# A change to a kernel

A Trainium2 kernel in Tile. Each change is traced through the code before it is run; then its result is given, and at the end why.

## The inputs

From the reference program:

~~~python
D_MODEL = 1024
BATCH = 1
SEQ = 256
DEPTH = 2
GRID_W = 64
CTX_LEN = 256
N_MIXERS = 3
N_CONV_LAYERS = (DEPTH + 2) // N_MIXERS
N_RET_LAYERS = (DEPTH + 1) // N_MIXERS
N_ATT_LAYERS = DEPTH // N_MIXERS
CONV_WIDTH = 31
RET_HEADS = 4
RET_QK_DIM = D_MODEL // RET_HEADS
RET_V_DIM = 2 * D_MODEL // RET_HEADS
RET_CHUNK = 128
ATT_Q_HEADS = 16
ATT_KV_HEADS = 4
ATT_HEAD_DIM = 64
ATT_WINDOW = 128
ATT_BLOCK = 128
FFN_HIDDEN = -(-8 * D_MODEL // (3 * 256)) * 256
ROPE_BASE = 10000.0
NORM_EPS = 1e-6
NEG_INF = -1e30
kernel_name = 'hybrid_conv_retention_swa_dit'
_drawn_inputs = setup_inputs
def setup_inputs(seed: int = 0) -> dict:
    key = jax.random.key(seed)
    ks = iter(jax.random.split(key, 32))
    nrm = lambda shape, scale: jax.random.normal(next(ks), shape, jnp.float32) * scale
    D = D_MODEL
    ret_proj = 2 * RET_HEADS * RET_QK_DIM + 2 * RET_HEADS * RET_V_DIM
    att_proj = (ATT_Q_HEADS + 2 * ATT_KV_HEADS) * ATT_HEAD_DIM
    gam = 1.0 - np.exp(np.linspace(np.log(1.0 / 32), np.log(1.0 / 512), RET_HEADS))
    dec_logit = jnp.asarray(np.log(gam / (1.0 - gam)), jnp.float32)
    return {
        'x': nrm((BATCH, SEQ, D), 1.0),
        'c': nrm((BATCH, D), 1.0),
        'ctx': nrm((BATCH, CTX_LEN, D), 1.0),
        'c_ctx': nrm((D,), 1.0),
        'ada_w': nrm((DEPTH, D, 6 * D), 0.5 * D ** -0.5),
        'ada_b': nrm((DEPTH, 6 * D), 0.01),
        'norm_mix': 1.0 + nrm((DEPTH, D), 0.02),
        'norm_ffn': 1.0 + nrm((DEPTH, D), 0.02),
        'conv_w1': nrm((N_CONV_LAYERS, D, 2 * D), D ** -0.5),
        'conv_b1': nrm((N_CONV_LAYERS, 2 * D), 0.01),
        'conv_dw': nrm((N_CONV_LAYERS, CONV_WIDTH, D), CONV_WIDTH ** -0.5),
        'conv_dw_b': nrm((N_CONV_LAYERS, D), 0.01),
        'conv_norm': 1.0 + nrm((N_CONV_LAYERS, D), 0.02),
        'conv_w2': nrm((N_CONV_LAYERS, D, D), D ** -0.5),
        'ret_w_in': nrm((N_RET_LAYERS, D, ret_proj), D ** -0.5),
        'ret_decay_f': dec_logit[None] + nrm((N_RET_LAYERS, RET_HEADS), 0.1),
        'ret_decay_b': dec_logit[None] + nrm((N_RET_LAYERS, RET_HEADS), 0.1),
        'ret_w_out': nrm((N_RET_LAYERS, RET_HEADS * RET_V_DIM, D), (RET_HEADS * RET_V_DIM) ** -0.5),
        'att_w_qkv': nrm((N_ATT_LAYERS, D, att_proj), D ** -0.5),
        'att_q_norm': 1.0 + nrm((N_ATT_LAYERS, ATT_HEAD_DIM), 0.02),
        'att_k_norm': 1.0 + nrm((N_ATT_LAYERS, ATT_HEAD_DIM), 0.02),
        'att_sink': nrm((N_ATT_LAYERS, ATT_Q_HEADS), 0.5),
        'att_w_o': nrm((N_ATT_LAYERS, ATT_Q_HEADS * ATT_HEAD_DIM, D), (ATT_Q_HEADS * ATT_HEAD_DIM) ** -0.5),
        'ffn_w_gu': nrm((DEPTH, D, 2 * FFN_HIDDEN), D ** -0.5),
        'ffn_w_down': nrm((DEPTH, FFN_HIDDEN, D), FFN_HIDDEN ** -0.5),
    }
def setup_inputs(seed=0):
    import zlib
    import numpy as np
    out = dict(_drawn_inputs(seed))
    spreads = {}
    factors = {'ada_b': 3.517,
     'norm_mix': 6.812,
     'norm_ffn': 6.538,
     'conv_b1': 8.0,
     'conv_dw_b': 8.0,
     'conv_norm': 8.0}
    for name, (base, spread) in spreads.items():
        noise = np.random.default_rng([zlib.crc32(name.encode()), seed]).standard_normal(out[name].shape)
        drawn = base * np.exp(spread * noise) if base else spread * noise
        out[name] = jnp.asarray(drawn.astype(out[name].dtype))
    for name, factor in factors.items():
        out[name] = (out[name] * factor).astype(out[name].dtype)
    return out
~~~

## The kernel

This version passes the check below. Parts that the changes do not touch are left out, as marked.

~~~python
from contextlib import ExitStack
import numpy as np
import concourse.bass as bass
from concourse import mybir
from concourse._compat import with_exitstack
F32 = mybir.dt.float32
F32R = mybir.dt.float32r
I32 = mybir.dt.int32
AF = mybir.ActivationFunctionType
ALU = mybir.AluOpType
PSUM = bass.MemoryType.PSUM
P = 128
D = 1024
KC = D // P
# ... lines 15 to 22 left out
EPS = 1e-6
# ... lines 24 to 26 left out
for _n, _w in (("cT", 16), ("ab", 96), ("ng", 32), ("b1", 16), ("dw", KC * TAPS), ("dwb", 8),
               ("cn", 8), ("dec", 8)):
# ... lines 29 to 32 left out
ADA_PAIRS = [(f, 8 + f) for f in range(8)]
ADA_PAIRS += [(16 + 2 * i, 17 + 2 * i) for i in range(4)]
ADA_PAIRS += [(24 + f, 32 + f) for f in range(8)]
ADA_ROWS = (5, 7)
ADA_PE = [i for i in range(20) if i not in ADA_ROWS]
# ... lines 38 to 40 left out
GROUPS = [4, 4, 4, 4, 4, 4, 4, 4]
POOL = [6, 6, 6, 6, 6, 6, 6, 5]
MAXG = 4
GLU_DVE = (7,)
LO_AT = 5
W1_AHEAD = 3
LO_DVE = (2, 3, 4, 5, 6, 7)
MEAN_AT = 3
Z4 = 2
WSPLIT = 4
# ... lines 51 to 59 stand in the diff
HD1 = 3
QK_POOL = (0, 1)
CTX1_AT = ((1, 1), (1, 2), (1, 3))
PIN_SPLIT = 1
V_POOL = 1
FFN_AT = (3, 3, 4, 2, 2)
LOAD_PIN = 2
ADAT_PIN = 1
OUT_W = 256
T3_W2 = (3, 4, 6, 7)
T3_DN = (2, 3, 4, 5)
@with_exitstack
def trunk_kernel(ctx: ExitStack, tc, x_in, ctx_in, cond, small, consts, rope, dist, ada, adas, adat,
                 w1a, w1b, dwd, w2, gu0, dn0, dn0l, wqk, wv, wg, wo, gu1, dn1, out):
    nc = tc.nc
    cp = ctx.enter_context(tc.tile_pool(name="cp", bufs=1))
    wp = ctx.enter_context(tc.tile_pool(name="wp", bufs=3))
    pA = ctx.enter_context(tc.tile_pool(name="pA", bufs=1))
    sp = ctx.enter_context(tc.tile_pool(name="sp", bufs=2))
    ps = ctx.enter_context(tc.tile_pool(name="ps", bufs=1, space=PSUM))
    cvs = ExitStack()
    cv = cvs.enter_context(tc.tile_pool(name="cv", bufs=1))
    def acc(name):
        return ps.tile([P, 512], F32, tag="acc", name=name, bufs=6)
    def aux(name):
        return ps.tile([P, 512], F32, tag="aux", name=name, bufs=2)
    pin = tc.keep_in_program_order
# ... lines 87 to 89 left out
    nc.scalar.activation(tabl, one, AF.Silu)
    junk0 = cv.tile([P, 4, 2 * YW], F32, tag="z4", name="junk0", bufs=Z4).rearrange("p q t -> p (q t)")
# ... lines 92 to 99 left out
    mean32 = cst[:, 258:290]
    sel2 = cst[:, 290:292]
# ... lines 102 to 105 left out
    def load_tokens(src, t0):
        for t in range(2):
            nc.sync.dma_start(res[:, t0 + t, :], src[t * P:(t + 1) * P, :])
    crow0 = cv.tile([P, 4, 2 * YW], F32, tag="z4", name="crow0", bufs=Z4)
    crow0 = crow0.rearrange("p q t -> p (q t)")[:, 0:2 * D]
    pcs = [acc(f"crow{q}") for q in range(4)]
    for q in range(4):
        for j in range(4):
            pin(nc.tensor.matmul(pcs[q][32 * j:32 * j + 32, :], one[0:1, :].to_broadcast([1, 32]),
# ... lines 115 to 122 left out
    def load(src, n=2048, name="w", also=lambda i: None):
        raw = wp.tile([P, 2048], F32, tag="raw", name="raw_" + name)
        also(nc.sync.dma_start(raw[:, :n], src))
        return raw
    def split_hi(raw, n, name, also=lambda i: None):
        out_ = []
        for c in range(0, n, 1024):
            m = min(1024, n - c)
            hi = wp.tile([P, 1024], F32R, tag="wh", name="wh_" + name, bufs=WSPLIT)
            lo = wp.tile([P, 1024], F32R, tag="wl", name="wl_" + name, bufs=WSPLIT)
            also(nc.scalar.activation(hi[:, :m], raw[:, c:c + m], AF.Copy))
            out_.append((hi, lo))
        return out_
    def split_lo(raw, n, parts, eng=None, also=lambda i: None):
        for i, (hi, lo) in enumerate(parts):
            c = 1024 * i
            m = min(1024, n - c)
            also((eng or nc.vector).tensor_tensor(lo[:, :m], raw[:, c:c + m], hi[:, :m].bitcast(F32), op=ALU.subtract))
    def weights(src, n=2048, name="w", also=lambda i: None, eng=None, order=lambda i: None):
        raw = load(src, n, name, order)
# ... lines 143 to 145 left out
    def weights_into(hi, lo, src, name, also=lambda i: None):
        raw = load(src, 2048, name)
        parts = [(hi[:, c:c + 1024], lo[:, c:c + 1024]) for c in (0, 1024)]
        for i, (a, b) in enumerate(parts):
            also(nc.scalar.activation(a, raw[:, 1024 * i:1024 * i + 1024], AF.Copy))
        split_lo(raw, 2048, parts, nc.gpsimd, also)
        return parts
    def kview(ws, width):
        per_ = 1024 // width
        def at(k, c=slice(0, None)):
            w = ws[k // per_]
            o = (k % per_) * width
            stop = width if c.stop is None else c.stop
            return w[0][:, o + c.start:o + stop], w[1][:, o + c.start:o + stop]
        return at
    def mm3(o, a, b, first, last, also=lambda i: None):
        also(nc.tensor.matmul(o, a[0], b[0], start=first, stop=False))
        also(nc.tensor.matmul(o, a[0], b[1], start=False, stop=False))
        also(nc.tensor.matmul(o, a[1], b[0], start=False, stop=last))
    def rsqrt(a, y, n, also=lambda i: None):
        nh = sp.tile([P, n], F32, tag="rs_h", name="rs_h")
        tt = sp.tile([P, n], F32, tag="rs_t", name="rs_t")
        also(nc.vector.tensor_scalar(y.bitcast(I32), a.bitcast(I32), -0.5, 1597463007.0, op0=ALU.mult, op1=ALU.add))
        also(nc.vector.tensor_scalar(nh, a, -0.5, None, op0=ALU.mult))
        for _ in range(3):
            for i in range(n):
                yi, ti = y[:, i:i + 1], tt[:, i:i + 1]
                also(nc.vector.tensor_scalar(ti, yi, yi, nh[:, i:i + 1], op0=ALU.mult, op1=ALU.mult))
            for i in range(n):
                yi, ti = y[:, i:i + 1], tt[:, i:i + 1]
                also(nc.vector.tensor_scalar(yi, ti, 1.5, yi, op0=ALU.add, op1=ALU.mult))
    def halves(t):
        return [t[:, 1024 * hf:1024 * hf + 1024].rearrange("p (k c) -> p k c", c=256) for hf in range(2)]
    def ada_load(i, also=lambda i: None):
        if i in ADA_K4:
            raw = [sp.tile([P, 1024], F32, tag="k4", name=f"raw_ada{i}", bufs=K4) for _ in range(2)]
            for hf in range(2):
                also(nc.sync.dma_start(raw[hf], ada[ADA_PE.index(i), :, 1024 * hf:1024 * hf + 1024]))
        else:
            r = load(ada[ADA_PE.index(i)], name=f"ada{i}", also=also)
            raw = [r[:, 0:1024], r[:, 1024:2048]]
        return [r.rearrange("p (k c) -> p k c", c=256) for r in raw]
    def ada_sums(i, raw=None, get=aux, also=lambda i: None):
        raw = ada_load(i) if raw is None else raw
        pa = get(f"ada{i}")
# ... lines 191 to 195 left out
    def ada_rows(i, pa, also=lambda i: None):
        sb = sp.tile([P, 256], F32, tag="adasb", name="adasb", bufs=3)
        also(nc.scalar.activation(sb, pa[:, 0:256], AF.Copy))
        return sb
    def ada_cols(i, pa, sb, also=lambda i: None):
# ... lines 201 to 203 left out
    def ada_mods(i, pa, also=lambda i: None):
# ... lines 205 to 208 left out
    def ada_block(i, raw=None):
# ... lines 210 to 222 left out
    def gate_to_rows(l, j, also=lambda i: None):
        c = 16 if j == 0 else 40
        pt = aux(f"gr{l}{j}")
        cs = sp.tile([P, 2, KC], F32, tag="gcs", name="gcs")
        also(nc.scalar.activation(cs, mods[l][:, c:c + KC, :].rearrange("p c s -> p s c"), AF.Copy))
        also(nc.tensor.transpose(pt[0:16, 0:P], cs.rearrange("p s c -> p (s c)"), ident))
        sb = sp.tile([16, P], F32, tag="grow", name="grow")
        also(nc.scalar.activation(sb, pt[0:16, 0:P], AF.Copy))
        d = dr.tile([2, D], F32, name=f"grd{l}{j}")
        also(nc.sync.dma_start(d.rearrange("s (c p) -> (s c) p", p=P), sb))
        gate_rows[l, j] = d
    def gate_bc(l, j, s, also=lambda i: None):
        g = sp.tile([P, D], F32, tag="k4", name=f"gate{l}{j}{s}", bufs=K4)
        also(nc.sync.dma_start(g, gate_rows[l, j][s:s + 1, :].to_broadcast([P, D])))
        return g
    def normed(tiles, xt=None, also=lambda i: None):
# ... lines 239 to 252 left out
        return (pool.tile([P, KC, 512], F32R, tag="ah", name="ah_" + name),
                pool.tile([P, KC, 512], F32R, tag="al", name="al_" + name))
    def t2(name):
        return sp.tile([P, 512], F32, tag="t2", name=name, bufs=T2)
    def split_to(hi, lo, t, also=lambda i: None, eng=None):
        also(nc.vector.tensor_copy(hi, t))
        also((eng or nc.vector).tensor_tensor(lo, t, hi.bitcast(F32), op=ALU.subtract))
    def norm(l, j, s, tiles, h, c0):
        norm_T(l, j, s, normed(tiles), h, c0)
    def norm_T(l, j, s, xs, h, c0, also=lambda i: None):
        for _ in norm_parts(l, j, s, xs, h, c0, also):
            pass
    def norm_parts(l, j, s, xs, h, c0, also=lambda i: None, also_split=lambda i: None):
        w = P * len(xs)
        fb = 512 // w
        for f0 in range(0, KC, fb):
            pt = aux(f"tr{l}{j}{s}").rearrange("p (f t) -> p f t", f=fb)
            for fi in range(fb):
                for i, xn in enumerate(xs):
                    also(nc.tensor.transpose(pt[:, fi, P * i:P * i + P], xn[:, P * (f0 + fi):P * (f0 + fi + 1)], ident))
            for fi in range(fb):
                A, B = mod_AB(l, j, f0 + fi, s)
                nc.scalar.activation(pt[:, fi, :], pt[:, fi, :], AF.Identity, scale=A, bias=B)
            split_to(h[0][:, f0:f0 + fb, c0:c0 + w], h[1][:, f0:f0 + fb, c0:c0 + w], pt, also_split)
            yield
    def residual(t, n, pacc, gate, also=lambda i: None, c=None, w=512):
        c = 512 * n if c is None else c
        sl, o = slice(c, c + w), c - 512 * n
        g = pacc[:, o:o + w]
        also(nc.vector.tensor_tensor(g, g, gate[:, sl], op=ALU.mult))
        also(nc.vector.tensor_tensor(res[:, t, sl], g, res[:, t, sl], op=ALU.add))
    h = new_act(pA, "h0")
    load_tokens(ctx_in, 2)
    xn4 = cv.tile([P, 4, D], F32, tag="big", name="xn4")
    w1r, w1br, ada0 = {}, {}, {}
    def start_load_ada(i):
        if i in ADA_ROWS:
            ada0[i] = [sp.tile([P, D], F32, tag="k4", name=f"raw_ada{i}", bufs=K4) for _ in range(2)]
            for c in range(2):
                pin(nc.sync.dma_start(ada0[i][c], adas[ADA_ROWS.index(i), :, D * c:D * c + D]))
        else:
            ada0[i] = ada_load(i, pin)
# ... lines 295 to 297 left out
    def w1_load(ch):
        if K_PAIRS <= ch < KC and ch not in w1br:
            w1br[ch] = load(w1b[ch - K_PAIRS], name=f"w1b{ch}", also=pin)
    def start_rows(f):
        for c in range(2):
            for s in range(2):
                pin(nc.vector.scalar_tensor_tensor(junk0[:, 0:D], ada0[f][c], 1.0, crow0[:, D * s:D * s + D],
                                                   op0=ALU.mult, op1=ALU.mult,
# ... lines 306 to 309 left out
        bias = ab[:, 0, c0:c1 + 1:c1 - c0].unsqueeze(2).to_broadcast([P, 2, 2])
        pin(nc.vector.tensor_tensor(m, m, bias, op=ALU.add))
# ... lines 312 to 315 left out
    cn = smc("cn")
    w1a_w = {}
    def start_products(f, p, g):
        wh, wl = w1a_w.get(f)
        c = slice(256 * p + 128 * g, 256 * p + 128 * g + 128)
        mm3(pa0[p][g], (wh[:, c], wl[:, c]), (h[0][:, f, :], h[1][:, f, :]), f == 0, f == KC - 1, pin)
    ada_mid0, tr0 = {}, {}
    def start_sums(f):
        if f < KC and f not in ADA_ROWS:
            pa = ada_sums(f, ada0.pop(f), acc, pin)
# ... lines 326 to 329 left out
    def start_T(f):
        tr0[f] = aux("tr_start")
# ... lines 332 to 340 left out
    def start_h(f):
        pt = tr0.pop(f)
        pin(mod_scale(0, 0, f, f + 1))
        for s in range(2):
            A, B = mod_AB(0, 0, f, s)
            pin(nc.scalar.activation(pt[:, TOK * s:TOK * s + TOK], pt[:, TOK * s:TOK * s + TOK], AF.Identity,
                                     scale=A, bias=B))
        split_to(h[0][:, f, :], h[1][:, f, :], pt, pin)
# ... lines 349 to 351 left out
    def piece(n):
        for _ in range(min(n, len(rows))):
            next(gens[rows.pop(0)])
# ... lines 355 to 358 left out
    start_loads("a0 w0 a1 w1 a5 a2 w2")
    pin(nc.sync.dma_start(sm[:, SMALL_1:], small[:, SMALL_1:]))
    xs = normed([0, 1], xn4[:, 0:2, :], pin)
    pin(nc.scalar.activation(csil[:, :, 0:2], smc("cT").rearrange("p (k c) -> p k c", c=2), AF.Silu))
    xs += normed([2, 3], xn4[:, 2:4, :], pin)
    for q in range(4):
        pin(nc.scalar.activation(crow0[:, 512 * q:512 * q + 512], pcs[q], AF.Silu))
# ... lines 366 to 370 left out
    pa0 = [(acc(f"a{p}"), acc(f"g{p}")) for p in range(K_PAIRS)]
# ... lines 372 to 385 left out
    yc = cv.tile([P, KC, 512], F32, tag="big", name="yc")
    def glu_gate(ch, pg):
        sg = cv.tile([P, 512], F32, tag="sg", name="sg", bufs=1)
        pin(nc.scalar.activation(sg, pg, AF.Sigmoid, bias=b1[:, KC + ch:KC + ch + 1]))
        return sg.rearrange("p (s t) -> p s t", s=2)
    def glu(ch, pa, sg):
        y = cv.tile([P, 2, YW], F32, tag="y", name="y", bufs=4)
        nc.gpsimd.memset(y[:, :, 0:PAD], 0.0)
        nc.gpsimd.memset(y[:, :, PAD + TOK:], 0.0)
        yv = y[:, :, PAD:PAD + TOK]
        av = pa.rearrange("p (s t) -> p s t", s=2)
        if ch in GLU_DVE:
            pin(nc.vector.scalar_tensor_tensor(yv, av, b1[:, ch:ch + 1], sg, op0=ALU.add, op1=ALU.mult))
        else:
# ... lines 400 to 418 stand in the diff
        for g in range(n):
            z4, dg = zd
            for q in range(4):
                m = z4[:, q, :].rearrange("p (s t) -> p s t", s=2)[:, :, 4 * g:4 * g + TOK]
                pin(nc.tensor.matmul(cb[32 * q:32 * q + 32, :], dg[:, g, q, :], m,
                                     start=(g == 0), stop=(g == n - 1)))
        return cb
    def tap(ch, y, j):
        return y[:, :, j:j + TOK], dw[:, ch, j:j + 1]
    def dwconv_pool(ch, y, negm0):
        pacc = cv.tile([P, 2, TOK], F32, tag="pacc", name="pacc", bufs=PACC)
        a, w = tap(ch, y, TAPS - 1)
        pin(nc.scalar.activation(pacc, a, AF.Identity, scale=w, bias=dwb[:, ch:ch + 1]))
        for j in range(TAPS - POOL[ch], TAPS - 1):
            a, w = tap(ch, y, j)
            pr = cv.tile([P, 2, TOK], F32, tag="pr", name="pr", bufs=3)
            pin(nc.scalar.activation(pr, a, AF.Copy, scale=w))
            pin(nc.gpsimd.tensor_tensor(pacc, pacc, pr, op=ALU.add))
            if j == TAPS - POOL[ch] + 1:
                yield pacc
        if negm0 is not None:
            pin(nc.gpsimd.tensor_tensor(pacc, pacc, negm0.rearrange("p (s t) -> p s t", s=2), op=ALU.add))
        yield pacc
    def dwconv_dve(ch, y, la, j0=0, j1=TAPS):
        cacc = la.rearrange("p (s t) -> p s t", s=2)
        b = 4 * GROUPS[ch]
        e = TAPS - POOL[ch]
        for j in range(max(b, j0), min(e, j1)):
            a, w = tap(ch, y, j)
            if j == b:
                pin(nc.vector.tensor_scalar(cacc, a, w, None, op0=ALU.mult))
            else:
                pin(nc.vector.scalar_tensor_tensor(cacc, a, w, cacc, op0=ALU.mult, op1=ALU.add))
    ada_raws = {}
    ada_mid = {}
    def begin(i):
        ada_mid[i] = ada_sums(i, ada_raws.pop(i), aux if i in ADA_AUX else acc, pin)
    def evict(i):
        ada_mid[i] = ada_mid[i], ada_rows(i, ada_mid[i], pin)
    def cols(i):
        ada_cols(i, *ada_mid[i], pin)
    def finish(i):
        ada_mods(i, ada_mid.pop(i)[0], pin)
    pst = aux("stats")
    sqs = {}
    def square(ch):
        sqs[ch] = cv.tile([P, 512], F32, tag="sq", name="sq", bufs=2)
        pin(nc.scalar.activation(sqs[ch], yc[:, ch, :], AF.Square))
# ... lines 467 to 473 stand in the diff
        for k in range(KC):
            mm3(dst, w(k, c), (h[0][:, k, :], h[1][:, k, :]), k == 0, k == KC - 1, pin)
    def provisional_mean():
        pm = aux("mean0")
        pin(nc.tensor.matmul(pm, neg_mean0, yc[:, 0, :], start=True, stop=True))
        negm0 = t2("negm0")
        pin(nc.scalar.activation(negm0, pm, AF.Copy))
        return negm0
    def centre(c):
        pin(nc.gpsimd.tensor_tensor(yc[:, c, :], yc[:, c, :], negm0, op=ALU.add))
    w2r = {}
    w2p = {}
    def split_w2(n, i, eng=None, also=lambda i: None):
        raw = w2r[n, i]
        w2p[n, i] = split_hi(raw, 2048, f"w2_{n}{i}", also)
        split_lo(raw, 2048, w2p[n, i], eng, also)
# ... lines 490 to 493 left out
        raw = w1br[ch]
        w1w[ch] = (raw, split_hi(raw, 2048, f"w1b{ch}", pin))
    def w1_lo(ch):
        raw, parts = w1w[ch]
        split_lo(raw, 2048, parts, nc.vector if ch in LO_DVE else nc.gpsimd, pin)
        w1w[ch] = kview(parts, 256)
# ... lines 500 to 507 left out
    def dve_taps(ch, j0, j1):
        if ch not in laccs:
            laccs[ch] = acc(f"lacc{ch}")
        dwconv_dve(ch, ys[ch], laccs[ch], j0, j1)
    def total(ch):
        o = yc[:, ch, :].rearrange("p (s t) -> p s t", s=2)
        pin(nc.vector.tensor_tensor(o, paccs.pop(ch), laccs.pop(ch).rearrange("p (s t) -> p s t", s=2), op=ALU.add))
        pin(nc.vector.tensor_tensor(o, o, cbs.pop(ch).rearrange("p (s t) -> p s t", s=2), op=ALU.add))
    sgs = [glu_gate(p, pa0[p][1]) if p == 0 else None for p in range(K_PAIRS)]
    for step in range(KC):
        d = step - 1
        c = max(step - 2, 0) if step > 1 else None
        if d >= 0:
            pool_taps(d)
        if step < K_PAIRS:
            pa, pg = pa0[step]
            sg = sgs[step] or glu_gate(step, pg)
        else:
            if step == 3:
                pg, pa = acc(f"g{step}"), acc(f"a{step}")
            else:
# ... lines 529 to 537 stand in the diff
            pair_half(step, 0, pa, w1w.pop(step))
        if step == 2:
            cbs[c] = dwconv_pe(c, zs4.pop(c))
        if step == MEAN_AT:
            negm0 = provisional_mean()
        if step < KC - 1:
            ys[step] = glu(step, pa, sg)
            if step == 0:
                w1_hi(K_PAIRS + 1)
            if step:
                w1_load(step + W1_AHEAD)
            if step > 1 and step + 2 < KC:
                w1_hi(step + 2)
            zs4[step] = bounce_in(step, bounce_out(step, ys[step]))
        if step == 3:
            for i in (8, 9):
                ada_raws[i] = ada_load(i, pin)
        if step == KC - 3:
            ada_raws[10] = ada_load(10, pin)
            w2r[0, 0] = load(w2[0, 0], name="w2_00", also=pin)
            ada_raws[11] = ada_load(11, pin)
        if d >= 0:
            cut = 4 * GROUPS[d] + LO_AT
            dve_taps(d, 0, cut)
            nxt = step + 1 if step > 1 else K_PAIRS + 1
            if K_PAIRS + 1 <= nxt < KC and nxt not in lo_done:
                w1_lo(nxt)
                lo_done.add(nxt)
            if step > 2:
                total(c)
            dve_taps(d, cut, TAPS)
            if step == 2:
                total(c)
# ... lines 571 to 580 stand in the diff
            pin(nc.scalar.activation(tabl, one, AF.Silu))
            zs4[step] = bounce_in(step, bounce_out(step, ys[step]))
    c, d = KC - 2, KC - 1
    begin(8)
    taps = dwconv_pool(d, ys[d], negm0)
    next(taps)
    evict(8)
    cbs[c] = dwconv_pe(c, zs4.pop(c))
    for paccs[d] in taps:
        pass
    cut = 4 * GROUPS[d] + LO_AT
# ... lines 592 to 684 stand in the diff
        zts[ch] = t2("zt")
        pin(nc.vector.tensor_tensor(zts[ch], yc[:, ch, :], prs, op=ALU.mult))
    pz = [acc(f"zs{i}") for i in range(2)]
    z_norm(0)
    for ch in range(KC):
# ... lines 690 to 709 stand in the diff
    for s in range(2):
        pin(nc.sync.dma_start(crow[:, s, :], cond[0:1, D * s:D * s + D].to_broadcast([P, D])))
        nc.scalar.activation(crow[:, s, :], crow[:, s, :], AF.Silu)
    junk = ad.tile([P, D], F32, name="junk")
    def ada_next(i):
        l, c0 = (0, 40 + 2 * i) if i < 4 else (1, 2 * (i - 4))
        raw = ad.tile([P, 2048], F32, tag="rawt", name=f"raw_adat{i}", bufs=2)
        (pin if i < ADAT_PIN else lambda i: None)(nc.sync.dma_start(raw, adat[i]))
        raw = raw.rearrange("p (c k) -> p c k", c=2)
        both = l == 0 or c0 < 2 * KC
        for c in range(2):
            for s in range(2 if both else 1):
                pin(nc.vector.scalar_tensor_tensor(junk, raw[:, c, :], 1.0, crow[:, s, :], op0=ALU.mult, op1=ALU.mult,
                                                   accum_out=mods[l][:, c0 + c, s:s + 1]))
        for s in range(2 if both else 1):
            m = mods[l][:, c0:c0 + 2, s]
            pin(nc.vector.tensor_tensor(m, m, ab[:, l, c0:c0 + 2], op=ALU.add))
    adr = list(range(28))
# ... lines 728 to 753 stand in the diff
                x0 = normed([0, 1], None, pin)
            if n and t == 3:
                if k == 0:
                    parts = norm_parts(0, 1, 0, x0, h, 0, pin)
                if k in T3_W2:
                    next(parts)
    x1 = normed([2, 3], None, pin)
    nc.gpsimd.memset(mods[1], 0.0)
    gates = None
    def gu_products(j, w, pa, pb, c0, c1, parts=None):
        for g, dst in enumerate((pa, pb)):
            c = slice(128 * g, 128 * g + 128)
            for k in range(KC):
                mm3(dst[:, c0:c1], w(k, c), (h[0][:, k, c0:c1], h[1][:, k, c0:c1]), k == 0, k == KC - 1,
# ... lines 768 to 772 left out
    for gi, (j0, gn) in enumerate(groups):
        hid = new_act(pA, f"hid{gi}")
        for j in range(j0, j0 + gn):
            if j > 1:
                fill_rows(-(-len(adr) // max(1, 20 - j)))
            w = kview(weights(gu0[j], name=f"gu0_{j}", eng=nc.gpsimd if j in GU_POOL else None, order=pin if j < LOAD_PIN else lambda i: None), 256)
            pa, pb = acc(f"fa{j}"), acc(f"fb{j}")
# ... lines 780 to 789 left out
            for j, w, pa, pb in early:
                sa = t2("sa")
                nc.scalar.activation(sa, pa, AF.Silu)
                t = t2("hidt")
                nc.vector.tensor_tensor(t, sa, pb, op=ALU.mult)
                split_to(hid[0][:, j - j0, :], hid[1][:, j - j0, :], t)
            early.clear()
        if gates is None:
            gate_to_rows(0, 1)
            gates = [gate_bc(0, 1, 0), gate_bc(0, 1, 1)]
        last = gi == len(groups) - 1
        if not last:
            for n in range(2):
                pw = [acc(f"dn{gi}{n}{t}") for t in range(4)]
                for kh in range(2):
                    w = kview(weights(dn0[4 * gi + 2 * n + kh], name=f"dn0_{gi}{n}{kh}"), 512)
                    for t in range(4):
                        tk = slice(P * t, P * t + P)
                        for k in range(4):
                            kk = 4 * kh + k
                            mm3(pw[t], (hid[0][:, kk, tk], hid[1][:, kk, tk]), w(k), kk == 0, kk == gn - 1)
                for t in range(4):
                    residual(t, n, pw[t], gates[t // 2])
        else:
            for n in range(2):
                pw = [acc(f"dnl{n}{t}") for t in range(4)]
                w = kview(sum((weights(dn0l[n, i], n=1024, name=f"dn0_l{n}{i}") for i in range(3)), []), 512)
                order = ([(t, k) for k in range(gn) for t in range(4)] if n == 0
                         else [(t, k) for t in range(4) for k in range(gn)])
                for t, k in order:
                    tk = slice(P * t, P * t + P)
                    late = pin if n and t > 1 else (lambda i: None)
                    mm3(pw[t], (hid[0][:, k, tk], hid[1][:, k, tk]), w(k), k == 0, k == gn - 1, late)
                    if k == gn - 1:
                        residual(t, n, pw[t], gates[t // 2], late)
# ... lines 825 to 839 left out
    rt = ctx.enter_context(tc.tile_pool(name="rt", bufs=1))
    Wd = pA.tile([P, HEADS, 4, TOK], F32, tag="al", name="Wd")
    dec = smc("dec")
    lg = rt.tile([P, 8], F32, name="lg")
    def decay_logs():
        t8 = [rt.tile([P, 8], F32, name=f"t8_{i}") for i in range(4)]
        nc.vector.tensor_scalar(t8[0], dec, 0.0, None, op0=ALU.min)
        nc.vector.scalar_tensor_tensor(t8[1], t8[0], 2.0, dec, op0=ALU.mult, op1=ALU.subtract)
        nc.scalar.activation(t8[1], t8[1], AF.Exp)
        nc.vector.tensor_scalar(t8[2], t8[1], 2.0, None, op0=ALU.add)
        nc.vector.reciprocal(t8[2], t8[2])
        nc.vector.tensor_tensor(t8[1], t8[1], t8[2], op=ALU.mult)
        nc.vector.tensor_tensor(t8[2], t8[1], t8[1], op=ALU.mult)
        nc.vector.tensor_scalar(t8[3], t8[2], 1.0 / 19, 1.0 / 17, op0=ALU.mult, op1=ALU.add)
        for q in range(15, 0, -2):
            nc.vector.tensor_tensor(t8[3], t8[3], t8[2], op=ALU.mult)
            nc.vector.tensor_scalar(t8[3], t8[3], 1.0 / q, None, op0=ALU.add)
        nc.vector.tensor_tensor(t8[3], t8[3], t8[1], op=ALU.mult)
        nc.vector.scalar_tensor_tensor(lg, t8[3], -2.0, t8[0], op0=ALU.mult, op1=ALU.add)
    def decay_tables():
        dt = []
        for i in range(2):
            d = sp.tile([P, 2, 512], F32, tag="k4", name="dist", bufs=K4)
            nc.sync.dma_start(d, dist[:, 2 * i:2 * i + 2, :])
            dt += [d[:, 0, :], d[:, 1, :]]
        for hd in range(HEADS):
# ... lines 866 to 869 left out
            nc.vector.tensor_scalar(e, dt[0], f, None, op0=ALU.mult)
            nc.vector.scalar_tensor_tensor(e, dt[1], b, e, op0=ALU.mult, op1=ALU.add)
            pin(nc.scalar.activation(wx, e, AF.Exp))
            for m in range(2):
                dg = Wd[:, hd, m, P * m:P * m + P]
                nc.vector.tensor_tensor(dg, dg, ident, op=ALU.add)
            pin(nc.scalar.activation(wc, dt[2], AF.Exp, scale=f))
            e = t2("e")
            pin(nc.scalar.activation(e, dt[3], AF.Exp, scale=b))
            nc.vector.tensor_tensor(wc, wc, e, op=ALU.add)
    decay_logs()
    def hs(k, t):
        tk = slice(P * t, P * t + P)
        return (h[0][:, k, tk], h[1][:, k, tk])
    def proj_half(dsts, w, kh, parts=None):
        for t, dst, c in dsts:
            for k in range(4):
                kk = 4 * kh + k
                mm3(dst, hs(kk, t), w(k, c), kk == 0, kk == KC - 1, pin if parts else lambda i: None)
                if parts and (t, k) in CTX1_AT:
                    next(parts)
    def proj(src, name, dsts, eng=None):
        for kh in range(2):
            proj_half(dsts, kview(weights(src[kh], name=f"{name}{kh}", eng=eng), 512), kh)
    def keys_c(pk, w, kh):
        for d in range(2):
            for k in range(4):
                kk = 4 * kh + k
                mm3(pk[d], w(k, slice(256 + P * d, 256 + P * d + P)),
                    (h[0][:, kk, TOK:2 * TOK], h[1][:, kk, TOK:2 * TOK]), kk == 0, kk == KC - 1)
    def rope_q(pq, also=lambda i: None):
# ... lines 901 to 913 left out
    for hd in range(HEADS):
# ... lines 915 to 952 left out
        for which in range(2):
            pt = aux(f"qkT{hd}{which}").rearrange("p (d t) -> p d t", d=2)
# ... lines 955 to 979 left out
            o4 = pA.tile([P, KC, 512], F32R, tag="ah", name="oT").rearrange("p k (b t) -> p b k t", b=2)
# ... lines 981 to 984 left out
        for t in range(2):
            tk = slice(P * t, P * t + P)
# ... lines 987 to 996 left out
        def o_split(t):
            pt = aux(f"oT{hd}{t}").rearrange("p (d t) -> p d t", d=4)
# ... lines 999 to 1004 left out
        def w_out(t, n, kh, k0=0, k1=4):
            tk = slice(P * t, P * t + P)
# ... lines 1007 to 1011 left out
        if hd % 2 == 1:
            if gate is None:
                gate = gate_bc(1, 0, 0)
            pw = [[acc(f"wo{hd}{n}{t}") for n in range(2)] for t in range(2)]
        w = {}
        def w_load(n, kh):
            src, name = wo[hd // 2, n, kh], f"wo{hd}{n}{kh}"
# ... lines 1019 to 1040 left out
        else:
# ... lines 1042 to 1055 left out
            g0 = weights_into(*[t.rearrange("p (k c) -> p k c", c=2048)[:, i] for t in
                                (pA.tile([P, 4096], F32R, tag="al", name="gu1_0"),) for i in range(2)], gu1[0, 0], "gu1_00", pin)
# ... lines 1058 to 1063 left out
    gate = gate_bc(1, 1, 0)
    py = [[acc(f"y{t}{n}") for n in range(2)] for t in range(2)]
    NB = HC // 2
    hids = {}
    def up_w(j):
# ... lines 1069 to 1077 left out
        return kview(p, 512)
    def up_products(j, w, t, also=lambda i: None, between=None):
        pu = acc(f"u{j}{t}")
        for kk in range(KC):
            mm3(pu, hs(kk, t), w(kk), kk == 0, kk == KC - 1, also)
# ... lines 1083 to 1085 left out
        nc.scalar.activation(sa, pu[:, 0:256], AF.Silu)
        hn = t2("hn")[:, 0:256]
        nc.vector.tensor_tensor(hn, sa, pu[:, 256:512], op=ALU.mult)
        return hn
    def up_hidden(j, tiles, hns, also=lambda i: None):
        n = len(tiles)
        pt = aux(f"hT{j}").rearrange("p (d t) -> p d t", d=2)[:, :, 0:P * n]
        for i, hn in enumerate(hns):
            for d in range(2):
                also(nc.tensor.transpose(pt[:, d, P * i:P * i + P], hn[:, P * d:P * d + P], ident))
        dst = [a[:, :, P * tiles[0]:P * tiles[0] + P * n] for a in hids[j]]
        nc.scalar.activation(dst[0], pt, AF.Copy)
        nc.vector.tensor_tensor(dst[1], pt, dst[0].bitcast(F32), op=ALU.subtract)
    def up(j, w, tiles):
        up_hidden(j, tiles, [up_products(j, w, t) for t in tiles])
    def down(j, also=lambda i: None):
        hid = hids.pop(j)
        w = kview(weights(dn1[j], name=f"dn1_{j}"), 1024)
        for t in range(2):
            tk = slice(P * t, P * t + P)
            for n in range(2):
                c = slice(512 * n, 512 * n + 512)
                for k in range(2):
                    mm3(py[t][n], (hid[0][:, k, tk], hid[1][:, k, tk]), w(k, c),
# ... lines 1110 to 1112 left out
    def finish_out(t, n):
        w = OUT_W if t and n else 512
        for c in range(512 * n, 512 * n + 512, w):
            residual(t, n, py[t][n], gate, pin, c, w)
# ... lines 1117 to 1133 left out
        for tiles in ([0], [1]) if j == NB - 1 else ([0, 1],):
# ... lines 1135 to 1138 left out
def _blk(w, kc, cols):
    return np.ascontiguousarray(w.reshape(kc, P, cols).transpose(1, 0, 2)).reshape(P, kc * cols)
# ... lines 1141 to 1143 left out
def _shape_constants():
    cst = np.zeros((P, CST_W), np.float32)
# ... lines 1146 to 1155 left out
    cols = (t % 64).astype(np.float32)
    inv = (np.float32(10000.0) ** (-np.arange(64, dtype=np.float32) / np.float32(64))).astype(np.float32)
    ar = (rows[:, None] * inv).astype(np.float64)
    ac = (cols[:, None] * inv).astype(np.float64)
# ... lines 1160 to 1169 left out
def kernel(**inputs):
# ... lines 1171 to 1175 left out
    cT = np.zeros((P, KC, 2), f32)
    cT[:, :, 0] = i["c"].reshape(KC, P).T
    cT[:, :, 1] = i["c_ctx"].reshape(KC, P).T
    small = np.zeros((P, SMALL_W), f32)
# ... lines 1180 to 1189 left out
    put("cn", _chunks_t(i["conv_norm"][0]))
    put("dec", np.broadcast_to(np.concatenate([i["ret_decay_f"][0], i["ret_decay_b"][0]])[None, :], (P, 8)))
    aw = i["ada_w"][0].reshape(KC, P, 48, P)
    order = np.array(ADA_PAIRS).reshape(-1)
    ada = aw[:, :, order, :].reshape(KC, P, 20, 256)[:, :, ADA_PE].transpose(2, 1, 0, 3)
    ada = np.ascontiguousarray(ada).reshape(len(ADA_PE), P, 2048)
    rows = [i["ada_w"][0][:, P * c:P * c + P].T for f in ADA_ROWS for c in ADA_PAIRS[f]]
    adas = np.ascontiguousarray(np.stack(rows, 0).reshape(-1, 2, P, D).transpose(0, 2, 1, 3)).reshape(-1, P, 2 * D)
    at = np.concatenate([i["ada_w"][0][:, 40 * P:], i["ada_w"][1]], 1)
    adat = np.ascontiguousarray(at.reshape(D, 28, 2, P).transpose(1, 3, 2, 0)).reshape(28, P, 2048)
    cond = np.concatenate([i["c"].reshape(-1), i["c_ctx"].reshape(-1)])[None, :]
# ... lines 1201 to 1210 stand in the diff
        a = w.reshape(K // (P * kb), kb, P, N // n, n).transpose(3, 0, 2, 1, 4)
        return np.ascontiguousarray(a).reshape(N // n, K // (P * kb), P, kb * n)
    w2 = nblk(i["conv_w2"][0], 4, 512)
    gu = i["ffn_w_gu"]
    g0 = gu[0].reshape(KC, P, 2, HC, P).transpose(3, 1, 0, 2, 4)
    gu0 = np.ascontiguousarray(g0).reshape(HC, P, 2048)
    dn = i["ffn_w_down"]
    parts = [nblk(dn[0][1024 * g:1024 * g + 1024], 4, 512).reshape(4, P, 2048) for g in range(2)]
    dn0 = np.concatenate(parts, 0)
# ... lines 1220 to 1231 left out
    vals = dict(x=i["x"][0], ctx=i["ctx"][0], cond=cond, small=small, consts=cst, rope=rope, dist=dist, ada=ada, adas=adas, adat=adat,
                w1a=w1a, w1b=w1b, dwd=dwd, w2=w2, gu0=gu0, dn0=dn0, dn0l=dn0l, wqk=wqk, wv=wv, wg=wg, wo=wo, gu1=gu1, dn1=dn1)
# ... lines 1234 to 1239 left out
    for j, (shape, dtype) in enumerate(_OUTS):
# ... lines 1241 to 1246 left out
~~~

## The check

Each version is built for the chip and then run in the instruction-level simulator with its race detector on. The run must end, and the outputs must be finite and agree with the reference within bounds. A version can fail by a data race, a semaphore race, a deadlock, NaN or inf, wrong values, a read of memory that it has not written, or a refusal by the build. The simulator fills memory that was never written with NaN and refuses most reads of bytes that still belong to an earlier tile. Tile gives a tile its slot at its first write; tiles of one tag take their slots in the order in which the code first writes them, while other ready work may be reordered; a deadlock over slots is found when the kernel is built.

## Change 1, to the kernel above

~~~diff
--- before.py
+++ after.py
@@ -51,9 +51,10 @@
 K4 = 5
 YW = TOK + 2 * PAD
 W2_AT = 3
+W2_ADA = (3, 4, 5, 6)
 PACC = 2
-ADA_AUX = (16, 17, 18, 19)
-ADA_K4 = (8, 9, 18)
+ADA_AUX = (14, 15, 16, 17, 18, 19)
+ADA_K4 = (8, 9, 16)
 T2 = 5
 GU_POOL = (0, 1)
 CTX_AT = ((1, 3), (1, 4), (1, 6), (1, 7))
@@ -400,19 +401,21 @@
             pin(nc.scalar.activation(yv, av, AF.Identity, bias=b1[:, ch:ch + 1]))
             pin(nc.gpsimd.tensor_tensor(yv, yv, sg, op=ALU.mult))
         return y
+    dgs = {}
     def bounce_out(ch, y):
+        n = GROUPS[ch]
+        dgs[ch] = cv.tile([P, MAXG, 4, 32], F32, tag="dg", name="dg", bufs=2)
+        pin(nc.sync.dma_start(dgs[ch][:, :n], dwd[:, ch, :n]))
         yd = dr.tile([4, 32, 2 * YW], F32, name=f"yd{ch}")
         pin(nc.sync.dma_start(yd.rearrange("q c t -> (q c) t"), y.rearrange("p s t -> p (s t)")))
         return yd
     def bounce_in(ch, yd):
-        n = GROUPS[ch]
-        dg = cv.tile([P, MAXG, 4, 32], F32, tag="dg", name="dg", bufs=2)
-        pin(nc.sync.dma_start(dg[:, :n], dwd[:, ch, :n]))
         z4 = cv.tile([P, 4, 2 * YW], F32, tag="z4", name="z4", bufs=Z4)
         w = 2 * YW - 3
-        for s in range(4):
-            pin(nc.sync.dma_start(z4[32 * s:32 * s + 32, :, 0:w], yd[:, :, s:s + w].rearrange("q c t -> c q t")))
-        return z4, dg
+        for q in range(4):
+            src = yd[q]
+            pin(nc.sync.dma_start(z4[:, q, 0:w], bass.AP(src.tensor, src.offset, [[2 * YW, 32], [1, 4], [1, w]])))
+        return z4, dgs.pop(ch)
     def dwconv_pe(ch, zd):
         cb = acc(f"cv{ch}")
         n = GROUPS[ch]
@@ -467,7 +470,7 @@
     def stats(ch):
         for i, src in enumerate((yc[:, ch, :], sqs.pop(ch))):
             q = 2 * (ch % 2) + i
-            pin(nc.tensor.matmul(pst[32 * q:32 * q + 32, :], mean32, src, start=(ch < 2), stop=(ch >= KC - 2)))
+            pin(nc.tensor.matmul(pst[32 * q:32 * q + 32, :], mean32, src, start=(ch < 2), stop=(ch >= KC - 3)))
     ys, zs4, cbs = {}, {}, {}
     def pair_half(ch, g, dst, w):
         c = slice(128 * g, 128 * g + 128)
@@ -529,9 +532,6 @@
                 pa, pg = acc(f"a{step}"), acc(f"g{step}")
             pair_half(step, 1, pg, w1w[step])
             sg = glu_gate(step, pg)
-        if step >= KC - 2:
-            stats(2 * (step - KC + 2))
-            stats(2 * (step - KC + 2) + 1)
         if step > 2:
             cbs[c] = dwconv_pe(c, zs4.pop(c))
         if step >= K_PAIRS:
@@ -571,10 +571,9 @@
         if step == MEAN_AT + 1:
             for i in range(MEAN_AT):
                 centre(i)
-        if step >= KC - 3:
-            i = 2 * (step - KC + 3)
-            square(i)
-            square(i + 1)
+        if step == KC - 1:
+            square(0)
+            square(1)
         if step == KC - 1:
             split_w2(0, 0, None, pin)
             ys[step] = glu(step, pa, sg)
@@ -592,93 +591,95 @@
     dve_taps(d, 0, cut)
     total(c)
     dve_taps(d, cut, TAPS)
-    fills = [pA.tile([P, 4096], F32, tag=tag, name=f"raw_fill_{tag}") for tag in ("ah", "al")]
-    pin(nc.gpsimd.memset(fills[0][:, 0:1], 0.0))
-    for i in range(12, 16):
-        t = fills[(i - 12) // 2][:, 2048 * (i % 2):2048 * (i % 2) + 2048]
+    def load_to(i, t):
         pin(nc.sync.dma_start(t, ada[ADA_PE.index(i)]))
         ada_raws[i] = halves(t)
+    def z4_tile(i):
+        return cv.tile([P, 4, 2 * YW], F32, tag="z4", name=f"raw_ada{i}", bufs=Z4).rearrange("p q t -> p (q t)")[:, 0:2048]
+    fill = pA.tile([P, 4096], F32, tag="ah", name="raw_fill")
+    for i in (12, 13):
+        load_to(i, fill[:, 2048 * (i % 2):2048 * (i % 2) + 2048])
+    load_to(14, z4_tile(14))
     w2r[0, 1] = load(w2[0, 1], name="w2_01", also=pin)
-    for i in (16, 17):
-        t = cv.tile([P, 4, 2 * YW], F32, tag="z4", name=f"raw_ada{i}", bufs=Z4).rearrange("p q t -> p (q t)")[:, 0:2048]
-        pin(nc.sync.dma_start(t, ada[ADA_PE.index(i)]))
-        ada_raws[i] = halves(t)
     cols(8)
     finish(8)
     begin(9)
-    stats(4)
-    stats(5)
-    square(c)
+    stats(0)
+    stats(1)
+    square(2)
+    square(3)
     evict(9)
     begin(10)
     cols(9)
     finish(9)
+    stats(2)
+    stats(3)
+    square(4)
+    square(5)
     evict(10)
-    stats(c)
+    begin(11)
     cols(10)
     finish(10)
-    begin(11)
-    cbs[d] = dwconv_pe(d, zs4.pop(d))
+    stats(4)
+    stats(5)
+    square(c)
     evict(11)
-    cols(11)
-    total(d)
-    finish(11)
-    square(d)
-    stats(KC - 1)
-    begin(12)
+    stats(c)
     srow = t2("srow")
     pin(nc.scalar.activation(srow, pst, AF.Copy))
-    evict(12)
-    ptk = aux("stats_t")
-    for t in range(4):
-        pin(nc.tensor.matmul(ptk[:, 2 * t:2 * t + 2], srow[:, P * t:P * t + P], sel2, start=True, stop=True))
-    pmd = aux("mean_bc")
-    for q in range(4):
-        pin(nc.tensor.matmul(pmd[32 * q:32 * q + 32, :], sel2[:, 0:1].to_broadcast([P, 32]), srow, start=True, stop=True))
-    mb = cv.tile([P, 512], F32, tag="sq", name="mb", bufs=2)
-    begin(13)
-    cols(12)
-    pin(nc.scalar.activation(mb, pmd, AF.Copy))
-    evict(13)
-    finish(12)
-    cols(13)
-    finish(13)
-    gate_to_rows(0, 0, pin)
-    gates = [gate_bc(0, 0, 0, pin), gate_bc(0, 0, 1, pin)]
+    cols(11)
+    finish(11)
+    cbs[d] = dwconv_pe(d, zs4.pop(d))
+    load_to(15, z4_tile(15))
+    ada_raws[16] = ada_load(16, pin)
+    ada_raws[17] = ada_load(17, pin)
     ada_raws[18] = ada_load(18, pin)
-    ada_raws[19] = ada_load(19, pin)
-    begin(14)
-    evict(14)
-    for ch in range(KC):
-        pin(nc.gpsimd.tensor_tensor(yc[:, ch, :], yc[:, ch, :], mb, op=ALU.subtract))
-    st = cv.tile([P, 4, 2], F32, name="st")
-    nc.vector.tensor_copy(st.rearrange("p t i -> p (t i)"), ptk[:, 0:8])
-    md, vv = st[:, :, 0], st[:, :, 1]
+    total(d)
+    square(d)
     def token_row(cols, name):
         pb = aux(name)
         for t in range(4):
             pin(nc.tensor.matmul(pb[:, P * t:P * t + P], cols[:, t:t + 1].to_broadcast([P, P]), ident,
                                  start=True, stop=True))
         return pb
-    mq = cv.tile([P, 4], F32, name="mq")
-    va = cv.tile([P, 4], F32, name="va")
+    ptk = aux("stats_t")
+    for t in range(4):
+        pin(nc.tensor.matmul(ptk[:, 2 * t:2 * t + 2], srow[:, P * t:P * t + P], sel2, start=True, stop=True))
+    st = cv.tile([P, 2, 8], F32, name="st")
+    pin(nc.vector.tensor_copy(st[:, 0, :], ptk[:, 0:8]))
+    for i, src in enumerate((yc[:, d, :], sqs.pop(d))):
+        for t in range(4):
+            pin(nc.tensor.matmul(ptk[:, 16 + 2 * t + i:17 + 2 * t + i], src[:, P * t:P * t + P], mean32[:, 0:1],
+                                 start=True, stop=True))
+        if not i:
+            begin(12)
+    pin(nc.vector.tensor_tensor(st[:, 1, :], ptk[:, 16:24], st[:, 0, :], op=ALU.add))
+    pin(nc.vector.tensor_tensor(ptk[:, 24:32], ptk[:, 16:24], st[:, 0, :], op=ALU.add))
+    md, vv = (st[:, 1, :].rearrange("p (t i) -> p t i", i=2)[:, :, i] for i in range(2))
+    mdp = ptk[:, 24:32].rearrange("p (t i) -> p t i", i=2)[:, :, 0]
+    evict(12)
+    pmd = token_row(md, "mean_bc")
+    mb = cv.tile([P, 512], F32, tag="sq", name="mb", bufs=2)
+    pin(nc.scalar.activation(mb, pmd, AF.Copy))
+    for ch in range(KC):
+        pin(nc.gpsimd.tensor_tensor(yc[:, ch, :], yc[:, ch, :], mb, op=ALU.subtract))
     rn = cv.tile([P, 4], F32, name="rn")
-    nc.vector.tensor_tensor(mq, md, md, op=ALU.mult)
-    nc.vector.scalar_tensor_tensor(va, vv, EPS, mq, op0=ALU.add, op1=ALU.subtract)
-    nh, pt = ptk[:, 8:12], ptk[:, 12:16]
-    nc.vector.tensor_scalar(rn.bitcast(I32), va.bitcast(I32), -0.5, 1597463007.0, op0=ALU.mult, op1=ALU.add)
-    nc.vector.tensor_scalar(nh, va, -0.5, None, op0=ALU.mult)
+    mq, va, nh, pt = (ptk[:, c:c + 4] for c in (32, 36, 8, 12))
+    pin(nc.vector.tensor_tensor(mq, mdp, md, op=ALU.mult))
+    pin(nc.vector.scalar_tensor_tensor(va, vv, EPS, mq, op0=ALU.add, op1=ALU.subtract))
+    pin(nc.vector.tensor_scalar(rn.bitcast(I32), va.bitcast(I32), -0.5, 1597463007.0, op0=ALU.mult, op1=ALU.add))
+    pin(nc.vector.tensor_scalar(nh, va, -0.5, None, op0=ALU.mult))
     for i in range(3):
-        nc.vector.tensor_tensor(pt, nh, rn, op=ALU.mult)
-        nc.vector.tensor_tensor(pt, pt, rn, op=ALU.mult)
-        nc.vector.scalar_tensor_tensor(rn, pt, 1.5, rn, op0=ALU.add, op1=ALU.mult)
+        pin(nc.vector.tensor_tensor(pt, nh, rn, op=ALU.mult))
+        pin(nc.vector.tensor_tensor(pt, pt, rn, op=ALU.mult))
+        pin(nc.vector.scalar_tensor_tensor(rn, pt, 1.5, rn, op0=ALU.add, op1=ALU.mult))
+    begin(13)
+    cols(12)
+    evict(13)
     prs = token_row(rn, "rstd_bc")
-    cols(14)
-    finish(14)
-    begin(15)
-    evict(15)
-    cols(15)
-    finish(15)
+    cols(13)
+    finish(12)
+    begin(14)
     z = new_act(pA, "z")
     zts = {}
     def z_norm(ch):
@@ -690,20 +691,48 @@
         if ch + 1 < KC:
             z_norm(ch + 1)
         zs = pz[ch % 2]
+        pin(nc.scalar.activation(z[0][:, ch, :], zts[ch], AF.Silu, scale=cn[:, ch:ch + 1]))
         pin(nc.scalar.activation(zs, zts[ch], AF.Silu, scale=cn[:, ch:ch + 1]))
-        split_to(z[0][:, ch, :], z[1][:, ch, :], zs, pin)
+        pin(nc.vector.tensor_tensor(z[1][:, ch, :], zs, z[0][:, ch, :].bitcast(F32), op=ALU.subtract))
         if ch == W2_AT:
             split_w2(0, 1, None, pin)
+        if ch == 0:
+            finish(13)
+            evict(14)
+            load_to(19, z4_tile(19))
+            w2r[1, 0] = load(w2[1, 0], name="w2_10", also=pin)
+        if ch == 1:
+            cols(14)
+            finish(14)
+            gate_to_rows(0, 0, pin)
+            gates = [gate_bc(0, 0, 0, pin), gate_bc(0, 0, 1, pin)]
         if ch in (2, 4):
-            begin(15 + ch // 2)
-            evict(15 + ch // 2)
+            begin(14 + ch // 2)
+            evict(14 + ch // 2)
         if ch in (3, 5):
-            cols(15 + ch // 2)
-            finish(15 + ch // 2)
+            cols(14 + ch // 2)
+            finish(14 + ch // 2)
+    w2r[1, 1] = load(w2[1, 1], name="w2_11", also=pin)
+    def w2_order(n):
+        return ([(t, k) for k in range(KC) for t in range(4)] if n == 0
+                else [(t, k) for t in range(4) for k in range(KC)])
+    pw = [acc(f"w2_0{t}") for t in range(4)]
+    w = kview(w2p[0, 0] + w2p[0, 1], 512)
+    for t, k in w2_order(0):
+        tk = slice(P * t, P * t + P)
+        mm3(pw[t], (z[0][:, k, tk], z[1][:, k, tk]), w(k), k == 0, k == KC - 1)
+        if k == KC - 1:
+            residual(t, 0, pw[t], gates[t // 2])
+        if t == 3 and k in W2_ADA:
+            i = 17 + W2_ADA.index(k)
+            if i > 17:
+                cols(i - 1)
+                finish(i - 1)
+            if i < 20:
+                begin(i)
+                evict(i)
     cvs.close()
     pB = ctx.enter_context(tc.tile_pool(name="pB", bufs=1))
-    for i in range(2):
-        w2r[1, i] = load(w2[1, i], name=f"w2_1{i}", also=pin)
     ads = ExitStack()
     ad = ads.enter_context(tc.tile_pool(name="ad", bufs=1))
     crow = ad.tile([P, 2, D], F32, name="crow")
@@ -728,26 +757,17 @@
     def fill_rows(n):
         for _ in range(min(n, len(adr))):
             ada_next(adr.pop(0))
-    for n in range(2):
+    for n in (1,):
         pw = [acc(f"w2_{n}{t}") for t in range(4)]
-        if n:
-            split_w2(n, 0)
-            split_w2(n, 1)
+        split_w2(n, 0)
+        split_w2(n, 1)
         w = kview(w2p[n, 0] + w2p[n, 1], 512)
-        order = ([(t, k) for k in range(KC) for t in range(4)] if n == 0
-                 else [(t, k) for t in range(4) for k in range(KC)])
-        for t, k in order:
+        for t, k in w2_order(n):
             tk = slice(P * t, P * t + P)
             last = pin if n and t > 1 else (lambda i: None)
             mm3(pw[t], (z[0][:, k, tk], z[1][:, k, tk]), w(k), k == 0, k == KC - 1, last)
             if k == KC - 1:
                 residual(t, n, pw[t], gates[t // 2], last)
-            if not n and t == 3 and k in (3, 5):
-                begin(18 + k // 5)
-                evict(18 + k // 5)
-            if not n and t == 3 and k in (4, 6):
-                cols(18 + k // 6)
-                finish(18 + k // 6)
             if n and (t, k) == (1, KC - 1):
                 mod_scale(0, 1)
                 h = new_act(pB, "h0f")
@@ -1201,10 +1221,10 @@
     w1 = i["conv_w1"][0].reshape(KC, P, 2, KC, P)
     w1a = np.ascontiguousarray(w1[:, :, :, :K_PAIRS].transpose(0, 1, 3, 2, 4)).reshape(KC, P, 256 * K_PAIRS)
     w1b = np.ascontiguousarray(w1[:, :, :, K_PAIRS:].transpose(3, 1, 0, 2, 4)).reshape(KC - K_PAIRS, P, 2048)
-    dwd = np.zeros((4, 32, KC, MAXG, 4, 32), f32)
+    dwd = np.zeros((32, 4, KC, MAXG, 4, 32), f32)
     dwt = i["conv_dw"][0][:4 * MAXG].reshape(MAXG, 4, KC, 4, 32)
     for c in range(32):
-        dwd[:, c, :, :, :, c] = dwt[:, :, :, :, c].transpose(1, 2, 0, 3)
+        dwd[c, :, :, :, :, c] = dwt[:, :, :, :, c].transpose(1, 2, 0, 3)
     dwd = dwd.reshape(P, KC, MAXG, 4, 32)
     def nblk(w, kb, n):
         K, N = w.shape
~~~

### Trace

1. Hunks in order.
- Constants: `W2_ADA` new; `ADA_AUX` gains 14, 15; `ADA_K4` has 16 in place of 18.
- `bounce_out` loads `dg` (tag dg, 2 slots); `bounce_in` fills z4 per q from a hand-built DRAM pattern.
- `stats`: stop bound becomes KC-3. Stats leave the step loop; squares 0 and 1 move to step 7, squares 2 to 5 to the tail.
- Tail: loads of 12-19 over ah, z4, k4, raw; channel 7's statistics go straight to `ptk` columns 16:24; rsqrt scratch moves to `ptk`.
- z loop: ACT writes `z[0]`; blocks 13-16, loads and gates move in. The w2 n=0 pass moves before `cvs.close()`, with blocks 17-19.
- Host: `dwd` is laid out [32, 4, ...].

2. z4 layout. YW = 256+30 = 286 (31 taps, 15 pads each side), 2*YW = 572, w = 569. Old: partition 32s+c. New: `[[2 * YW, 32], [1, 4], [1, w]]` enumerates partition 4c+s and reads yd[q, c, s+t]. First: c=0, s=0, elements 0..568. Middle: c=16, s=2, partition 66, elements 2..570 of row 16. Last: c=31, s=3, elements 3..571, exactly the row's end. Rows q keep `src.offset`. The repeated source elements are allowed by the Trainium skill's DMA page, since only destinations may not repeat.

3. Does the weight side match? `dwt[:, :, :, :, c]` is (g, s, ch, q); transpose(1,2,0,3) gives (s, ch, g, q), the shape of `dwd[c, :, :, :, :, c]`. Reshaping (32,4) to P gives 4c+s. `dwconv_pe` contracts over all partitions, so only agreement matters. The largest column read is 286+12+255 = 553, below 569. Channels agree.

4. Is the transfer legal and ordered? The destination is [128, 569], the source [32, 4, 569]: 72832 elements each, but unlike shapes. The SBUF side walks partitions in dim 0 alone. Whether the builder demands equal shapes is not printed. `src.tensor` is still the DRAM tile written by `bounce_out`, so the read-after-write is seen through that tensor, as far as the lines show. This stays a residual doubt.

5. dg slots. `bounce_out` runs before `bounce_in`, so `dgs.pop(ch)` finds its entry. dg of step 2 takes dg 0's slot, whose reader `dwconv_pe(0)` stands earlier in step 2. At step 7 the slot is dg 5's, read earlier in the same step. At step 0 nothing holds it. No wait turns back.

6. Squares and statistics. Squares 0,1 at step 7; stats 0,1; squares 2,3; stats 2,3; squares 4,5; stats 4,5; square 6; stats 6: two sq slots suffice. Starts are at ch 0 and 1 in four distinct quadrants, stops at 5 (odd) and 6 (even). `srow` follows stats(6), and channel 7 is absent from pst. Centring of 0..2 at step 4 precedes their squares. `mb` takes square 6's slot after its reader.

7. Channel 7. `src[:, tk].T @ mean32[:, 0:1]` gives a [128,1] column at 16+2t+i; t=0: 16, 17; t=3: 22, 23. mean32's fill is left out; its 32 columns feed 32 rows, and column 0 is taken to be the mean weight. DVE adds st[:, 0, :], the seven-channel sums in the same (t, i) order. `md` has stride 2, offset 0; `vv` offset 1. `token_row(md)` gives md[n] on every row, which is the mean broadcast formerly made from srow.

8. Does `start=True` in ptk damage columns 0:8? Per the Trainium skill's PSUM page it clears bits, not data, and those columns were copied to st first. No later matmul accumulates there. Scratch at 8:16 and 24:40 is written by DVE before each read.

9. Two PSUM inputs on DVE? The PSUM page says a second one reads as zeros. mq: mdp PSUM, md SBUF. va: vv SBUF, mq PSUM. nh: va alone. pt: nh or pt PSUM with rn SBUF. rn: pt PSUM, rn SBUF. z[1]: zs PSUM, z[0] SBUF. Each takes one; all writes are 4-byte.

10. aux slots (2): pst is free after srow; ptk, pmd; pmd is free after mb, so prs takes it; block 14 takes ptk's slot after the pinned rsqrt. prs lives until z_norm(7), at ch 6. The other slot runs 14 (finish at ch 1), gr00, 15 (2-3), 16 (4-5). Then 17, 18, 19 in w2. Each begin follows the preceding finish. acc (6): block 13 ends at ch 0; pz two plus pw four is six, with 17-19 in aux.

11. Blocks covered: 8-11, 12, 13, 14, ch 2 gives 15, ch 4 gives 16. In w2: k=3 begins 17; k=4 finishes 17, begins 18; k=5 begins 19; k=6 finishes 19, and i=20 begins nothing. All precede `mod_scale(0, 1)`. The gate columns 16..23 are pairs 8-11, complete before `gate_to_rows`.

12. Load slots. raw (3): ada10, w2_00, ada11; w2_01 waits for begin(10); ada17 for `split_w2(0, 0)` at step 7; ada18 for begin(11). w2_10, queued at ch 0, waits for `split_w2(0, 1)` at ch 3. Could the sync queue lock? Behind it stand only the gate transfers, first needed by w2 residuals; ada15, 16, 19 are queued ahead. w2_11 waits for begin(17), whose raw data is already queued ahead; gates also precede w2_11. No cycle.

13. z4: 14 takes slot 6, 15 slot 7 after `dwconv_pe(d)`, 19 takes 14's slot after begin(14). 2048 of 2288 elements fit. k4 (5): 8 and 9 take four, 16 the fifth and 8's first; gates follow in freed slots. ah: the fill lands after h's last products, and z[0]'s first write follows begin(13). The removed memset on `fills[0]` carried no data; the DMA becomes the first writer and takes the slot wait. 19's reader comes before `cvs.close()`.

14. ACT writing F32R `z[0]` from the same Silu input as zs: z[1] = zs - z[0] holds the rest of the value. Both wh/wl splits fill four slots; the second pair's splits follow the n=0 products. SBUF growth is 64 bytes for st against removed mq and va.

15. No certain fault emerges. The riskiest access is the z4 load through `bass.AP` with a [32, 4, w] source: its arithmetic closes on `dwd[c, :, :, :, :, c]` and the final element 571, while the builder's view of unlike shapes stays open. The long sync queue waits are closed by the order of ch 3's split before the gates' first use. The forecast is a pass, with a build refusal as the main alternative.

Verdict before the run: it passes the check (chance of passing: 80 in 100).

### Result

The version passed the check. It also gave the right result on a Trainium2 chip.

## Why change 1 passed

A near version deadlocked:

~~~text
DeadlockException: Deadlock detected!
Tile raw_w2_10_1628 (needed by I-1629, InstDMACopy from kernel.py::126) is waiting for a slot of tag 'raw' of pool 'wp' (bufs=3); all of that tag's slots are held by raw_ada17_1515, raw_ada18_1517, raw_w2_01_1415.
Tile gr00_1637 (needed by I-1640, InstMatmult from kernel.py::229) is waiting for a slot of tag 'aux' of pool 'ps' (bufs=2); all of that tag's slots are held by ada14_1602, rstd_bc_1593.
If the tiles on a line above must be live at the same time, raise bufs= for their tag or give some of them another tag.
  line 1263, in kernel: with _tile.TileContext(nc, schedule_with_timeline_sim=True) as tc:
~~~

From that version to this one:

~~~diff
--- before.py
+++ after.py
@@ -704,7 +704,7 @@
         if ch == 1:
             cols(14)
+            finish(14)
             gate_to_rows(0, 0, pin)
             gates = [gate_bc(0, 0, 0, pin), gate_bc(0, 0, 1, pin)]
-            finish(14)
         if ch in (2, 4):
             begin(14 + ch // 2)
~~~

The tightest place is the `aux` tag, which has two slots. During the z loop `rstd_bc` holds one until `z_norm(7)`, called at `ch` 6. Block 14 is now in `ADA_AUX` and holds the other. `gate_to_rows(0, 0, pin)` must therefore find block 14 released. The line that does this is `finish(14)`, placed directly before it: block 14's last pinned use precedes the first write of `gr00`.

The near version put `finish(14)` after the gates. Its message shows `gr00` (I-1640) waiting while `ada14` and `rstd_bc` hold both slots, exactly the pair that the move leaves live. Neither releasing use comes ahead of the pinned transpose that writes `gr00`.

The other line, `raw_w2_10` waiting behind `raw_ada17`, `raw_ada18` and `raw_w2_01`, is likely a consequence: `w2_01` is released by `split_w2(0, 1, None, pin)` at `ch` 3, later in the order. In the passing version that wait clears.

The rule comes from the message and the code: a pinned first write must not precede, in program order, the pinned last use of the tile whose slot it needs, when that last use is held up behind work that waits for the write. The bodies of `ada_mods` and `pin` are not printed, so the exact chain between engines is likely, not shown.

The trace in hindsight. The forecast was right. Step 10 decided it: "14 (finish at ch 1), gr00" is the order the near version breaks. Step 12 is false in "w2_01 waits for begin(10)": `w2_00` is released by `split_w2(0, 0, None, pin)` in step 7, before `begin(10)`, so `w2_01` can take that slot; `ada17` and `ada18` then wait for `begin(10)` and `begin(11)`. The conclusion stands. Step 14 is false in "SBUF growth is 64 bytes": `st` goes from 32 to 64 bytes per partition, and the removed `mq` and `va` give back 32, so the net is 0 before padding. The result settles step 4's doubt: the build accepts the [32, 4, w] source for 128 partitions. Step 7 rested on `mean32`'s unprinted contents, step 4 on the builder's shape rule.

To carry over. When a block moves into a two-slot PSUM tag inside a pinned sequence, list both holders at each new first write and check that one holder's last pinned use stands earlier in program order.
